# A change to a kernel

A Trainium2 kernel in raw Bass. Each change is traced through the code before it is run; then its result is given, and at the end why.

## The inputs

From the reference program:

~~~python
D_MODEL = 2048
BATCH = 1
SEQ = 512
DEPTH = 1
DEC_BATCH = 8
DEC_SEQ = 8
PAST_LEN = 4096
PAGE_SIZE = 128
CONV_DIM = D_MODEL
CONV_WIDTH = 3
GLA_HEADS = 4
GLA_DK_TOT = D_MODEL // 2
GLA_DV_TOT = D_MODEL
GLA_DK = GLA_DK_TOT // GLA_HEADS
GLA_DV = GLA_DV_TOT // GLA_HEADS
GLA_RANK = 16
GLA_TAU = 16.0
GLA_CHUNK = 64
NORM_EPS = 1e-6
SPLITS = (D_MODEL, D_MODEL, CONV_DIM, CONV_DIM, CONV_DIM, CONV_DIM,
          GLA_DK_TOT, GLA_DK_TOT, GLA_DV_TOT, GLA_DV_TOT, GLA_RANK)
IN_WIDTH = 2 * D_MODEL + 4 * CONV_DIM + 2 * GLA_DK_TOT + 2 * GLA_DV_TOT + GLA_RANK
kernel_name = "hybrid_shortconv_gla_step"
_drawn_inputs = setup_inputs
def setup_inputs(seed: int = 0) -> dict:
    key = jax.random.key(seed)
    ks = jax.random.split(key, 16)
    f32 = jnp.float32
    x_prompt = jax.random.normal(ks[0], (BATCH, SEQ, D_MODEL), f32)
    x_sample = jax.random.normal(ks[1], (DEC_BATCH, DEC_SEQ, D_MODEL), f32)
    state_conv = jax.random.normal(ks[2], (DEPTH, DEC_BATCH, CONV_WIDTH - 1, CONV_DIM), f32)
    state_gla = 0.5 * jax.random.normal(ks[3], (DEPTH, DEC_BATCH, GLA_HEADS, GLA_DK, GLA_DV), f32)
    norm_g = 1.0 + 0.02 * jax.random.normal(ks[4], (DEPTH, D_MODEL), f32)
    w_in = jax.random.normal(ks[5], (DEPTH, D_MODEL, IN_WIDTH), f32) * D_MODEL ** -0.5
    conv_w = jax.random.normal(ks[6], (DEPTH, CONV_WIDTH, CONV_DIM), f32) * CONV_WIDTH ** -0.5
    w_alpha2 = jax.random.normal(ks[7], (DEPTH, GLA_RANK, GLA_DK_TOT), f32) * GLA_RANK ** -0.5
    b_alpha = 0.01 * jax.random.normal(ks[8], (DEPTH, GLA_DK_TOT), f32)
    gla_norm_g = 1.0 + 0.02 * jax.random.normal(ks[9], (DEPTH, GLA_DV), f32)
    w_branch_a = jax.random.normal(ks[10], (DEPTH, CONV_DIM, D_MODEL), f32) * CONV_DIM ** -0.5
    w_branch_b = jax.random.normal(ks[11], (DEPTH, GLA_DV_TOT, D_MODEL), f32) * GLA_DV_TOT ** -0.5
    w_out = jax.random.normal(ks[12], (DEPTH, D_MODEL, D_MODEL), f32) * D_MODEL ** -0.5
    final_norm_g = 1.0 + 0.02 * jax.random.normal(ks[13], (D_MODEL,), f32)
    return {"x_prompt": x_prompt, "x_sample": x_sample, "state_conv": state_conv,
            "state_gla": state_gla, "norm_g": norm_g, "w_in": w_in, "conv_w": conv_w,
            "w_alpha2": w_alpha2, "b_alpha": b_alpha, "gla_norm_g": gla_norm_g,
            "w_branch_a": w_branch_a, "w_branch_b": w_branch_b, "w_out": w_out,
            "final_norm_g": final_norm_g}
def setup_inputs(seed=0):
    import zlib
    import numpy as np
    out = dict(_drawn_inputs(seed))
    spreads = {}
    factors = {'b_alpha': 8.0, 'gla_norm_g': 8.0, 'final_norm_g': 2.773}
    for name, (base, spread) in spreads.items():
        noise = np.random.default_rng([zlib.crc32(name.encode()), seed]).standard_normal(out[name].shape)
        drawn = base * np.exp(spread * noise) if base else spread * noise
        out[name] = __import__('jax').numpy.asarray(drawn.astype(out[name].dtype))
    for name, factor in factors.items():
        out[name] = (out[name] * factor).astype(out[name].dtype)
    return out
~~~

## The kernel

This version passes the check below. Parts that the changes do not touch are left out, as marked.

~~~python
from contextlib import ExitStack
import concourse.bass as bass
from concourse import mybir
ALU = mybir.AluOpType
ACT = mybir.ActivationFunctionType
AX_X = mybir.AxisListType.X
F32 = mybir.dt.float32
F32R = mybir.dt.float32r
U8 = mybir.dt.uint8
P = 128
EPS = 1e-6
TAU = 16.0
# ... lines 13 to 45 left out
NPAIR = PAIR_C + PAIRS_O
# ... lines 47 to 57 left out
def hybrid_kernel(nc, x_prompt, x_sample, state_conv, state_gla, norm_g, w_in, conv_w, w_alpha2,
# ... lines 59 to 61 left out
    D = x_prompt.shape[2]
    TP = x_prompt.shape[1]
    NS, LS = x_sample.shape[0], x_sample.shape[1]
    TS = NS * LS
    T = TP + TS
    H, DK, DV = state_gla.shape[2:]
    RANK = w_alpha2.shape[1]
    KT = D // P
    NT = TP // P
    KK, VV = DK // P, DV // P
    CH = KT // H
    UNIT = KT * P
# ... lines 74 to 79 left out
    S0 = P - TS
    NB = NT + NS
    assert (KT, NT, KK, VV, CH, TS, RANK) == (16, 4, 2, 4, 4, 64, 16)
# ... lines 83 to 97 left out
    o_d = nc.dram_tensor("o_d", [KT, P, T], F32, kind="Internal").ap()
    c_d = nc.dram_tensor("c_d", [P, KT * 2 * NS + 64], F32, kind="Internal").ap()
    gate_d = nc.dram_tensor("gate_d", [2, KT, P, T], F32, kind="Internal").ap()
    ma_d = nc.dram_tensor("ma_d", [KT, P, T], F32, kind="Internal").ap()
# ... lines 102 to 105 left out
    with ctx:
# ... lines 107 to 109 left out
        ctx.enter_context(nc.sbuf_tensor("arena", [P, arena_bytes // 4], F32))
# ... lines 111 to 120 left out
        raw = [put(f"raw{n}", [P, UNIT], F32) for n in range(2)]
        w_hi = [put(f"w_hi{n}", [P, UNIT], F32R) for n in range(2)]
        w_lo = [put(f"w_lo{n}", [P, UNIT], F32R) for n in range(2)]
# ... lines 124 to 139 left out
        conv_state = nc.alloc_sbuf_tensor_at("conv_state", [P, KT, 2 * NS], F32, offset=gate_at)
        mix_at = cursor["at"]
        mix_tile = put("mix_tile", [P, 2, T], F32)
        u_row = nc.alloc_sbuf_tensor_at("u_row", [P, 2, TP + 2], F32, offset=mix_at)
# ... lines 144 to 149 left out
        pair = put("pair", [P, TS], F32)
# ... lines 151 to 155 left out
        act_y = put("act_y", [P, KT, 2, T], F32R)
        y_end = cursor["at"]
        y_f32 = nc.alloc_sbuf_tensor_at("y_f32", [P, KT, 2, T], F32, offset=y_at)
# ... lines 159 to 187 left out
        lr_t = put("lr_t", [P, T], F32)
# ... lines 189 to 195 left out
        q_pad = put("q_pad", [P, 2, KK, 2, TS // 2], F32)
# ... lines 197 to 201 left out
        sq_s = nc.alloc_sbuf_tensor_at("sq_s", [P, VV * TS], F32, offset=kd_one_at)
        assert VV * TS <= DK
# ... lines 204 to 224 left out
        sum_4, state_c = spare(3)[:, 0, :], spare(3)[:, 1, 0:KT * 2 * NS]
        tail_c, vec_c = spare(5)[:, 0, 0:KT * (2 * NS + 2)], spare(5)[:, 1, 0:64]
        tail_rows = [spare(6 + b // 2)[0:2 * NS + 2, b % 2, 0:2 * P] for b in range(4)]
        acc = [ctx.enter_context(nc.psum_tensor(f"acc{n}", [P, 1024], F32)) for n in range(2)]
        bank = ctx.enter_context(nc.psum_tensor("bank", [P, 4, 512], F32))
        A0 = 512 - HALF
        half_bank = [acc[1][:, n * 512:(n + 1) * 512] for n in range(2)]
        b_gram, b_chunk = acc[0][:, 0:512], [acc[0][:, 0:512], acc[0][:, 512:1024]]
        b_keys = b_chunk[1]
        b_out, b_smp = bank[:, 2, :], bank[:, 3, :]
        cbal, cconv, cgla = 0, 8, 8 + 3 * KT
        NVEC = cgla + VV
        G4 = 4
        NXT = (NT + 1) * (KT // G4)
        S = {}
# ... lines 240 to 247 left out
        hi_ready, lo_ready, code_done = sem("hi_ready"), sem("lo_ready"), sem("code_done")
# ... lines 249 to 252 left out
        xt_done, h_hi, h_lo = sem("xt_done"), sem("h_hi"), sem("h_lo")
        lr_saved, lr_split, w2_split, c_out = sem("lr_saved"), sem("lr_split"), sem("w2_split"), sem("c_out")
# ... lines 255 to 297 left out
        START = 1
# ... lines 299 to 319 left out
        def load_unit(sp, u, src, par):
            if u >= 2:
                wait_turn(sp, lo_ready, u - 1 + START)
            k, c = src.shape[1], src.shape[2]
            sp.dma_start(raw[par][:, :].rearrange("p (k c) -> p k c", k=k), src).then_inc(raw_in[par], 16)
        def round_hi(act, u, par, turns):
            act.wait_ge(raw_in[par], 16 * turns)
            if u == 2:
                act.wait_ge(code_done, 1)
            elif u > 2:
                act.wait_ge(half_done, 2 * (u - 2))
# ... lines 331 to 336 stand in the diff
        def y_of(k, b, j):
            return act_y[:, k, b, j * HALF:(j + 1) * HALF]
        def slot_of(slot, b, f32=False):
            if isinstance(slot, int):
                return (x_f32 if f32 else act_x)[:, slot, 1 - b, :, :]
# ... lines 342 to 349 left out
        def psum_of(u):
            if u % 2 == 0:
                return [bank[:, n, 0:HALF] for n in range(3)]
            return [bank[:, 3, 0:HALF], acc[0][:, 0:HALF], acc[0][:, 512:512 + HALF]]
# ... lines 354 to 415 left out
        def _(sp):
# ... lines 417 to 419 left out
            for t in range(1, NT):
                sp.dma_start(x_rows[:, t, :], x_prompt[0, t * P:(t + 1) * P, :]).then_inc(x_in[t], 16)
                if t == 2:
                    sp.wait_ge(zeroed, 1)
                    sp.dma_start(raw[0][:, :].rearrange("p (k c) -> p k c", k=KT)[:, :, 0:RANK],
                                 w_in_k[:, :, c_lr:c_lr + RANK]).then_inc(raw_in[0], 16)
            sp.dma_start(x_rows[0:TS, NT, :], xs_rows).then_inc(x_in[NT], 16)
# ... lines 427 to 468 left out
            for u in range(NPAIR):
# ... lines 470 to 472 left out
                if u == 0:
                    sp.wait_ge(lo_ready, U_O - 1 + START)
# ... lines 475 to 479 left out
                if u == 1:
                    sp.wait_ge(lo_ready, U_O + START)
# ... lines 482 to 495 left out
                if u == 0:
                    sp.wait_ge(lo_ready, U_O + START)
# ... lines 498 to 507 left out
        def _(pool):
            nc.gpsimd.memset(raw[0][:, :], 0.0).then_inc(zeroed, 1)
            pool.dma_start(vec_rows[cbal:cbal + 8, :], b_alpha[0].rearrange("(k p) -> k p", p=P)).then_inc(const_in, 16)
            pool.dma_start(vec_rows[cconv:cconv + 3 * KT, :],
# ... lines 512 to 514 left out
            pool.dma_start(conv_rows[:, :], state_conv[0].rearrange("s r d -> (s r) d")).then_inc(const_in, 16)
            for g in range(2):
                w = TS // 2
                for r in range(0, P, w):
                    pool.dma_start(seq_sel[r:r + w, g * (NS // 2):(g + 1) * (NS // 2)],
                                   const_f32[S0 + g * w:S0 + (g + 1) * w,
# ... lines 521 to 526 stand in the diff
                    pool.dma_start(w2_rows[r0:r0 + RANK, :], w_alpha2[0, :, i * DK:(i + 1) * DK]).then_inc(w2_in, 16)
            nc.gpsimd.memset(w2_rows[:, :], 0.0).then_inc(zeroed, 1)
            pool.wait_ge(zeroed, 2)
            pool.dma_start(reset[:, :], const_f32[:, P:P + T]).then_inc(reset_in, 16)
            load_w2(0)
            pool.wait_ge(cst_ready, 1)
            pool.dma_start(c_d[:, 0:KT * 2 * NS], conv_state[:, :, :].rearrange("p k r -> p (k r)")).then_inc(c_out, 16)
            pool.dma_start(c_d[:, KT * 2 * NS:], cvec[:, :]).then_inc(c_out, 16)
# ... lines 535 to 544 left out
            for h in range(NH):
# ... lines 546 to 567 left out
                if i is not None:
                    w = P if c < NT else TS
# ... lines 570 to 623 left out
            pool.dma_start(state_c, c_d[:, 0:KT * 2 * NS]).then_inc(c_in, 16)
            pool.dma_start(vec_c, c_d[:, KT * 2 * NS:]).then_inc(c_in, 16)
# ... lines 626 to 702 left out
            def load_rows(m):
                cols = slice(m * 2 * P, (m + 1) * 2 * P)
                at = rows_of(m, range(NT + 1))
                for dst, src in ((at[:, 0:NT, :], x_prompt[0].rearrange("(t p) c -> p t c", p=P)[:, :, cols]),
                                 (at[0:S0, NT, :], x_prompt[0, LAST:TP, cols]), (at[S0:P, NT, :], xs_rows[:, cols]),
# ... lines 708 to 730 left out
        MID = TP // 2
# ... lines 732 to 734 left out
        def half_parts(j):
            left = HALF - MID
            if j == 0:
                return (slice(0, MID), slice(0, MID)), (slice(MID, HALF), slice(TP - 1, TP - 1 - left, -1))
            return (slice(0, TP - HALF), slice(TP - 1 - left, MID - 1, -1)), (slice(TP - HALF, HALF), slice(TP, T))
        def queries(tokens, l, turned=False):
            if l == len(LEVELS):
                return tokens
            B = LEVELS[l]
            first = 0 if turned else B
            return tokens.rearrange("p (c n) -> p c n", n=2 * B)[:, :, first:first + B]
        def of_both(tile, l, keys, ref=False):
            B = LEVELS[l]
            at = (0 if keys else MID) + ((B - 1 if keys else B) if ref else 0)
            first = tile[:, at:at + 1]
            return bass.AP(tensor=first.tensor, offset=first.offset,
                           ap=[list(first.ap[0]), [2 * B, MID // (2 * B)],
                               [(MID + 1 if ref else MID + B) if keys else -(MID + 1) if ref else B - MID, 2],
                               [0 if ref else 1, B]])
        def blocks_of(tile, l, keys):
            B = LEVELS[l]
            return tile[:, 0 if keys else MID:MID if keys else TP].rearrange("p (c h n) -> p c h n", h=2, n=B)
        def row_blocks(g):
            W = TS // 2
            return [slice(r, r + W) for r in (S0 + g * W, g * W, P - (g + 1) * W, (1 - g) * W)]
        def prompt_blocks(t, n):
            return t[:, :, 0:TP].rearrange("p k (c n) -> p k c n", n=n)
# ... lines 762 to 769 stand in the diff
            def row_squares(t):
                n = P if t < NT else TS
                act.wait_ge(x_in[t], 16)
                if t:
                    act.wait_ge(sq_done, t)
                A(w_lo[1][0:n, :], x_rows[0:n, t, :], ACT.Square,
                  accum_out=stat[0:n, t:t + 1]).then_inc(sq_done, 1)
            def row_roots(first, last):
                act.wait_ge(sq_done, last + 1)
                A(stat[:, 16 + first:17 + last], stat[:, first:last + 1], ACT.Sqrt, bias=eps[:, :], scale=1.0 / D
# ... lines 780 to 786 left out
            act.wait_ge(eps_set, 1)
            A(stat[:, 40:41], eps[:, :], ACT.Sqrt)
            row_root(0)
            row_root(1)
            for t in range(NT + 1):
                if t == 1:
# ... lines 793 to 809 stand in the diff
                if p in (0, 3, 6):
                    act.wait_ge(piece_in[src][u % 2], 16 * (u // PER_BUF[src] + 1))
                else:
                    act.wait_ge(w_sum, sums_before(g))
                if g >= RING:
                    act.wait_ge(prod_done, g - RING + 1)
                A(ring_hi[g % RING][:, :], piece_of[src][u % 2][:, :], ACT.Copy).then_inc(part_hi, 1)
            def save_half(v):
# ... lines 818 to 828 left out
                elif n < 4:
                    if i and n + j == 0:
                        act.wait_ge(gram_done, NLEVEL * i)
                    for of, to in half_parts(j):
                        if n < 2:
                            ins = A(qk[:, 1, n, to], src[:, of], ACT.Copy)
                        else:
                            ins = A(qk[:, 0, n - 2, to], src[:, of], ACT.Copy, scale=DK ** -0.5)
                    ins.then_inc(half_saved, 1)
                else:
# ... lines 839 to 843 left out
                    for of, to in half_parts(j):
                        ins = A(mix_tile[:, m % 2, to], src[:, of], ACT.Copy)
                    ins.then_inc(half_saved, 1)
            def chunk_outputs(i, c):
# ... lines 848 to 858 left out
                A(o_c[:, c % 2, :, :], ap, ACT.Copy).then_inc(chunk_sq, 1)
            def root(h, i, c):
                w = P if c < NT else TS
# ... lines 862 to 865 left out
            def save_kd(i, n):
# ... lines 867 to 869 left out
                A(kd_rows[:, 2 * n:2 * n + 2, :], b_out, ACT.Copy).then_inc(kd_saved, 1)
            def save_keys(i):
# ... lines 872 to 874 left out
                A(kd_seq[:, :, :], b_keys.rearrange("p (g d) -> p g d", g=2), ACT.Copy).then_inc(key_hi, 1)
            def save_v(i, m):
# ... lines 877 to 879 left out
                two = bank[:, 0:2, :].rearrange("p b c -> p (b c)")
                A(v_rows[:, :, m * P:(m + 1) * P], two[:, 0:NCH * P].rearrange("p (t c) -> p t c", c=P), ACT.Copy
                  ).then_inc(v_saved, 1)
            def seq_values(i):
# ... lines 884 to 886 left out
                for g in range(2):
                    own, under, _, _ = row_blocks(g)
                    A(v2[own, g, :], v_rows[own, NT, :], ACT.Copy)
                    ins = A(v2[under, g, :], v_rows[own, NT, :], ACT.Copy)
                ins.then_inc(v2_hi, 1)
            def mask_keys(i, j):
# ... lines 893 to 897 left out
                A(kd_one[:, :], kd_seq[:, j // (NS // 2), :].bitcast(F32), ACT.Copy, scale=seq_sel[:, j:j + 1]
                  ).then_inc(kd_hi, 1)
            def level_exp(i, l):
                act.wait_ge(lvl_diff, i * len(LEVELS) + l + 1)
                B = LEVELS[l]
# ... lines 903 to 909 left out
            def abs_logits(i):
                act.wait_ge(logits, i + 1)
                for kk in range(KK):
                    b = cvec[:, i * KK + cbal + kk:i * KK + cbal + kk + 1]
                    A(dec[:, kk, 0:TP], (b_smp, b_out)[kk], ACT.Abs, bias=b)
                    ins = A(dec[:, kk, TP:T], b_gram[:, kk * TS:(kk + 1) * TS], ACT.Abs, bias=b)
# ... lines 916 to 930 left out
            for h in range(NH):
# ... lines 932 to 943 left out
                if i is not None:
                    act.wait_ge(seq_mm, i * NS + NS)
                    A(q_state[:, :], b_smp, ACT.Copy).then_inc(inter_saved, 1)
# ... lines 947 to 978 left out
                if h - NH in (-6, -5, -2, -1):
                    q = {-6: 0, -5: 1, -2: 2, -1: 3}[h - NH]
                    act.wait_ge(x_raw, q + 1)
                    A(act_x[:, q, 1, :, :], x_f32[:, q, 0, :, :], ACT.Copy).then_inc(x_hi, 1)
# ... lines 983 to 985 left out
            def save(u, b, dst, p):
                act.wait_ge(prod_done, NPROD * u + p + 1)
                A(dst[:, :], psum_of(u)[b], ACT.Copy).then_inc(part_saved, 1)
# ... lines 989 to 1005 left out
            def save_tails(r):
# ... lines 1007 to 1009 left out
                for b in range(4):
                    ins = A(tail_rows[b], acc[1][0:2 * NS + 2, b * 2 * P:(b + 1) * 2 * P], ACT.Copy)
                ins.then_inc(tail_saved, 1)
            def slice_hi(u, p):
                m = u - PAIR_B
                act.wait_ge(c_made, 2 * m + (1 if p == 4 else 2))
                A(high_at(p), made_at(m, p), ACT.Copy).then_inc(t_hi, 1)
            def rest_hi(n):
# ... lines 1018 to 1030 left out
                A(slot_of(SLOTS[3][p], 0)[:, k0:k1, :], src, ACT.Copy).then_inc(x_hi, 1)
# ... lines 1032 to 1040 left out
            def save_c21(u):
                act.wait_ge(prod_done, NPROD * u + NPROD)
                act.wait_ge(c11_read, u + 1)
                A(mix[u % 2][:, 1, 0:HALF], psum_of(u)[1], ACT.Copy, scale=-1.0).then_inc(c21_act, 1)
            for u in range(NPAIR):
                kind = kind_of(u)
                last = kind_of(u - 1) if u else "branch"
                for p in range(NPROD):
# ... lines 1049 to 1067 left out
                    if p == 0 and last == "c":
                        act.wait_ge(prod_done, NPROD * u)
                        A(c_tile[1][:, 0, :], psum_of(u - 1)[1], ACT.Copy).then_inc(c21_act, 1)
# ... lines 1071 to 1088 left out
                    for h, start in ((1, PAIR_A), (2, PAIR_B)):
                        q = SPLITS[h - 1].get(g - (start - 1) * NPROD)
                        if q is not None:
# ... lines 1092 to 1096 left out
                            A(slot_of(slot, 0), slot_of(slot, 1, True), ACT.Copy).then_inc(x_hi, 1)
                    m = u - PAIR_B
                    if 0 <= m < MADE and p == 5:
                        act.wait_ge(c11_read, u + 1)
                        A(slot_of(SLOTS[3][0], 0)[:, m, :], made_at(m, 0), ACT.Copy).then_inc(x_hi, 1)
# ... lines 1102 to 1117 left out
            def scale_row(t, count):
# ... lines 1119 to 1122 left out
                for _, part in parts_of_row(t):
                    ins = A(part, part, ACT.Copy, scale=stat[:, 24 + t:25 + t])
# ... lines 1125 to 1133 left out
            squares(L, LATE, 1, 2, L + 1, L + 2)
            scale_row(SCALED_BY_ACT[0], 1)
            root_out(LATE, 2)
            scale_row(SCALED_BY_ACT[1], 2)
        @block.tensor
# ... lines 1139 to 1146 stand in the diff
                return mm
            def stay_warm(n):
                for _ in range(n):
                    nc.tensor.transpose(bank[:, 0, 0:P], ident[:, :], ident[:, :])
            def turn_constants():
                pe.wait_ge(const_in, 16 * 13)
                nc.tensor.transpose(bank[:, 1, 256:256 + NVEC], vec_rows[0:NVEC, :], ident[0:NVEC, 0:NVEC])
                for k in range(KT):
                    tr = nc.tensor.transpose(bank[:, 1, k * 2 * NS:(k + 1) * 2 * NS], conv_rows[:, k * P:(k + 1) * P],
                                             ident[0:2 * NS, 0:2 * NS])
                tr.then_inc(cst_t, 1)
            pe.wait_ge(g_in, 16)
            pe.wait_ge(mean_set, 1)
            for b in range(4):
# ... lines 1161 to 1188 stand in the diff
                if i:
                    pe.wait_ge(lvl_merged, NLEVEL * i)
                    pe.wait_ge(kd_saved, 2 * i)
                    if i > 1:
                        pe.wait_ge(inter_saved, i - 1)
                        pe.wait_ge(ssq_ready, NCH * (i - 1))
                for kk in range(KK):
                    w = w2_r[:, kk * P:(kk + 1) * P]
                    nc.tensor.matmul((b_smp, b_out)[kk], w, lr_r[0:LR_END, 0:TP], start=True, stop=True)
                    mm = nc.tensor.matmul(b_gram[:, kk * TS:(kk + 1) * TS], w, lr_r[0:LR_END, TP:T],
                                          start=True, stop=True)
                mm.then_inc(logits, 1)
            def turn_kd(i, n):
# ... lines 1202 to 1208 left out
                for c in range(2):
                    t0 = (n * 2 + c) * P
                    for kk in range(KK):
                        o = (c * KK + kk) * P
                        tr = nc.tensor.transpose(b_out[:, o:o + P], mix_tile[:, kk, t0:t0 + P], ident[:, :])
                        if n == 0:
                            tr = nc.tensor.transpose(b_keys[:, o:o + P], dec[:, kk, c * P:(c + 1) * P], ident[:, :])
                tr.then_inc(kd_turned, 1)
            def turn_v(i, m):
# ... lines 1218 to 1222 left out
                two = bank[:, 0:2, :].rearrange("p b c -> p (b c)")
                for c in range(NCH):
                    t0 = c * P if c < NT else LAST
                    tr = nc.tensor.transpose(two[:, c * P:(c + 1) * P], mix_tile[:, m % 2, t0:t0 + P], ident[:, :])
                tr.then_inc(v_turned, 1)
            def level(i, l):
# ... lines 1229 to 1244 left out
                if l < len(LEVELS) and 2 * LEVELS[l] <= LS:
                    for kk in range(KK):
                        mm = nc.tensor.matmul(b_gram[:, G_S:G_S + TS // 2], dec[:, kk, LAST:T],
                                              queries(dec[:, kk, TP:T], l),
                                              start=(kk == 0), stop=(kk == KK - 1))
                if l == len(LEVELS) - 1:
                    for kk in range(KK):
                        mm = nc.tensor.matmul(b_gram[:, G_S + TS:G_S + 2 * TS], qk[:, 1, kk, LAST:T],
                                              qk[:, 0, kk, TP:T], start=(kk == 0), stop=(kk == KK - 1))
                mm.then_inc(gram_done, 1)
            def pair_queries(i, a):
# ... lines 1256 to 1262 left out
                for b in range(2):
                    for kk in range(KK):
                        r = (b * KK + kk) * (TS // 2)
                        nc.tensor.matmul(b_smp[r:r + TS // 2, :], q_pad[:, a % 2, kk, b, :], state_of(2 * a + b)[:, kk, :],
                                         start=(a == 0), stop=(a == NS // 2 - 1))
            def sample(i, j):
# ... lines 1269 to 1274 left out
                for kk in range(KK):
                    mm = nc.tensor.matmul(bank[:, kk, :], kd_one[:, kk * P:(kk + 1) * P],
# ... lines 1277 to 1303 left out
            def sample_outputs(i, v):
# ... lines 1305 to 1309 left out
                out = b_out[:, v * TS:(v + 1) * TS]
                nc.tensor.matmul(out, q_state[:, v * P:(v + 1) * P], pair[:, :], start=True, stop=False)
                mm = nc.tensor.matmul(out, v_rows[S0:P, NT, v * P:(v + 1) * P], scores[S0:P, TP:T],
# ... lines 1313 to 1315 left out
            def mean(h, i, c):
                w = P if c < NT else TS
                pe.wait_ge(ssq_ready, i * NCH + c + 1)
                pe.wait_ge(half_saved, h + 1)
                nc.tensor.matmul(half_bank[h % 2][:, HALF:HALF + w], mean_w[:, :], ssq[:, 0:w], start=True, stop=True
                                 ).then_inc(mean_mm, 1)
            for h in range(NH):
                u, j = U_BODY + h // 2, h % 2
                par = u % 2
# ... lines 1325 to 1331 stand in the diff
                if j == 0:
                    pe.wait_ge(lo_ready, u + 1 + START)
                i = head_at(h - 1, AT_CHUNK[NT])
# ... lines 1335 to 1340 stand in the diff
                mm.then_inc(half_done, 1)
                i = head_at(h, AT_LOGITS)
                if i is not None:
                    logits_of(i)
                if h == AT_MASKS:
                    pe.wait_ge(neg_part, 1)
                    pe.wait_ge(abs_done, 1)
                    for l in range(len(LEVELS)):
                        tr = nc.tensor.transpose(acc[0][:, l * P:(l + 1) * P], mask_stage[:, l * P:(l + 1) * P],
                                                 ident[:, :])
                    tr.then_inc(cst_t, 1)
# ... lines 1352 to 1373 left out
            def turn_tails(r):
# ... lines 1375 to 1379 left out
                for q in range(KH):
                    t = r * 4 + q % 4 + q // 4 * KH
                    tr = nc.tensor.transpose(acc[1][0:2 * NS + 2, q * P:(q + 1) * P],
                                             tail_c[:, t * (2 * NS + 2):(t + 1) * (2 * NS + 2)], ident[:, :])
                tr.then_inc(tail_turned, 1)
# ... lines 1385 to 1387 left out
            def turn_out(u, n):
# ... lines 1389 to 1397 left out
                for c in range(NT + 1):
                    tr = turned(u, n, c, acc[1][:, c * P:(c + 1) * P])
                tr.then_inc(out_turned, 1)
            def turn_early():
# ... lines 1402 to 1404 left out
                for n in range(2):
                    for c in EARLY:
                        o = (2 * EARLY.index(c) + n) * P
                        tr = turned(NPAIR - 1, n, c, acc[1][:, o:o + P])
                tr.then_inc(out_turned, 1)
                for c in LATE:
                    tr = turned(NPAIR - 1, 0, c, acc[1][:, (4 + c) * P:(5 + c) * P])
                tr.then_inc(out_turned, 1)
            def turn_late():
                pe.wait_ge(c11_read, NPAIR - 1)
                pe.wait_ge(*c21_done(NPAIR - 1))
                for c in LATE:
                    tr = turned(NPAIR - 1, 1, c, bank[:, 0, c * P:(c + 1) * P])
                tr.then_inc(out_turned, 1)
# ... lines 1419 to 1474 left out
        def _(dve):
            V = nc.vector
            dve.sem_inc(lo_ready, START)
# ... lines 1478 to 1500 left out
            def spread_g(b):
                dve.wait_ge(g_spread, b + 1)
                V.tensor_scalar(g_rows[:, b * 512:(b + 1) * 512], bank[:, b, :], float(DV), None, ALU.mult
# ... lines 1504 to 1506 left out
            def scale_rows(t):
                n = P if t < NT else TS
# ... lines 1509 to 1520 left out
            for t in range(NT + 1):
                if t == 1:
                    dve.wait_ge(hi_ready, 1)
                    lr_w = w_hi[0][:, :].rearrange("p (k c) -> p k c", k=KT)
                    V.tensor_tensor(lr_w[:, :, LR_LO:LR_LO + RANK],
                                    raw[0][:, :].rearrange("p (k c) -> p k c", k=KT)[:, :, 0:RANK],
                                    lr_w[:, :, 0:RANK].bitcast(F32), ALU.subtract).then_inc(lo_ready, 1)
                if t < NT:
                    scale_rows(t + 1)
                n = P if t < NT else TS
# ... lines 1531 to 1540 stand in the diff
            V.tensor_scalar(cvec[:, NVEC:NVEC + VV], cvec[:, cgla:cgla + VV], -1.0, None, ALU.mult)
# ... lines 1542 to 1548 stand in the diff
            low, high = (slice(r, r + RANK) for r in LR_ROWS[2:])
            link(V.tensor_copy(scores[code, :], lr_t[code, :]))
            link(V.tensor_copy(lr_r[0:LR_END, :], lr_t[0:LR_END, :]))
            V.tensor_copy(lr_r[high, :], lr_r[code, :].bitcast(F32))
            V.tensor_tensor(lr_r[low, :], scores[code, :], lr_r[code, :].bitcast(F32), ALU.subtract
                            ).then_inc(lr_split, 1)
            def split_w2(i):
# ... lines 1556 to 1559 left out
                V.tensor_tensor(w2_r[high, :], w2_rows[high, :], w2_r[high, :].bitcast(F32), ALU.subtract
                                ).then_inc(w2_split, 1)
            split_w2(0)
            def split_lo(g):
                u, p = g // NPROD, g % NPROD
                dve.wait_ge(part_hi, g + 1)
                V.tensor_tensor(ring_lo[g % RING][:, :], piece_of[SOURCE[p]][u % 2][:, :],
                                ring_hi[g % RING][:, :].bitcast(F32), ALU.subtract).then_inc(part_lo, 1)
            def add_pieces(g):
# ... lines 1569 to 1579 left out
                if p == 4:
                    ins = V.tensor_tensor(a21, a11, a22, ALU.subtract)
# ... lines 1582 to 1586 left out
            def h_diff(q, a, b, step):
                low, high = x_f32[:, q, 0, :, :], x_f32[:, q, 1, :, :]
                if step == 0:
                    link(V.tensor_tensor(low, h_of(*a, 1), h_of(*b, 1), ALU.subtract))
                if step == 1:
                    link(V.tensor_tensor(high, h_of(*a, 0), h_of(*b, 0), ALU.subtract))
# ... lines 1593 to 1595 left out
            def h_neg(q, t, b, step):
                low = x_f32[:, q, 0, :, :]
                if step == 0:
                    link(V.scalar_tensor_tensor(out=low, in0=x_f32[:, t, 0, :, :], scalar=-1.0, in1=h_of(*b, 0),
                                                op0=ALU.mult, op1=ALU.subtract))
                if step == 1:
                    link(V.tensor_tensor(low, low, h_of(*b, 1), ALU.subtract))
                    dve.sem_inc(x_raw, 1)
            def x_low(q):
                V.tensor_tensor(act_x[:, q, 0, :, :], x_f32[:, q, 0, :, :], act_x[:, q, 1, :, :].bitcast(F32),
                                ALU.subtract).then_inc(x_lo, 1)
            def level_diff(i, l):
                if l == 0:
                    dve.wait_ge(kd_turned, 2 * i + 1)
                B = LEVELS[l]
                if l:
                    dve.wait_ge(gram_done, i * NLEVEL + l)
                for kk in range(KK):
                    for keys in (True, False):
                        ins = V.tensor_tensor(blocks_of(dec[:, kk], l, keys), of_both(cum[:, kk], l, keys),
                                              of_both(cum[:, kk], l, keys, True), ALU.subtract)
                    if 2 * B <= LS:
                        c = sample_blocks(cum, 2 * B)[:, kk]
                        ref = c[:, :, B - 1:B].to_broadcast(list(c.shape))
                        ins = V.tensor_tensor(sample_blocks(dec, 2 * B)[:, kk], c, ref, ALU.subtract)
                ins.then_inc(lvl_diff, 1)
            def level_mult(i, l):
                B = LEVELS[l]
# ... lines 1624 to 1626 left out
                for kk in range(KK):
# ... lines 1628 to 1630 left out
                    if 2 * B <= LS:
                        for half in range(2):
                            a, b = (t[:, kk, TP:T].rearrange("p (c n) -> p c n", n=2 * B)[:, :, half * B:(half + 1) * B]
# ... lines 1634 to 1636 left out
            def level_merge(i, l):
                if l == 0:
                    if i:
                        dve.wait_ge(chunk_mm, (i - 1) * NCH + NT)
                    link(V.memset(scores[:, 0:TP], 0.0))
                if l == 3:
                    if i:
                        dve.wait_ge(chunk_mm, i * NCH)
                    link(V.memset(scores[:, TP:T], 0.0))
# ... lines 1646 to 1654 left out
                if l < len(LEVELS) and 2 * LEVELS[l] <= LS:
                    ins = V.copy_predicated(queries(scores[S0:P, TP:T], l), queries(masks[S0:P, l, S0:P], l),
                                            b_gram[S0:P, G_S:G_S + TS // 2].rearrange("p (c n) -> p c n", n=LEVELS[l]))
                if l == len(LEVELS) - 1:
                    link(ins)
                    ins = V.copy_predicated(scores[S0:P, TP:T], masks[S0:P, l + 1, S0:P],
                                            b_gram[S0:P, G_S + TS:G_S + 2 * TS])
                ins.then_inc(lvl_merged, 1)
            def sample_update(i, j):
                dve.wait_ge(seq_mm, i * NS + j + 1)
                for kk in range(KK):
                    st = state_of(j)[:, kk, :]
                    V.scalar_tensor_tensor(out=st, in0=st, scalar=decay_end[:, kk, NT + j:NT + j + 1],
                                           in1=bank[:, kk, :], op0=ALU.mult, op1=ALU.add).then_inc(seq_upd, 1)
            def pad_queries(i, a):
# ... lines 1670 to 1676 left out
                two = qe[:, :, TP + 2 * a * LS:TP + 2 * (a + 1) * LS].rearrange("p k (b c) -> p k b c", b=2)
                V.tensor_copy(q_pad[:, a % 2, :, :, a * LS:(a + 1) * LS], two).then_inc(q_set, 1)
            def key_parts(i):
                dve.wait_ge(key_hi, i + 1)
                V.tensor_tensor(kd_seq[0:S0, :, :], b_keys[0:S0, :].rearrange("p (g d) -> p g d", g=2),
                                kd_seq[0:S0, :, :].bitcast(F32), ALU.subtract).then_inc(seq_kd, 1)
            def seq_values(i):
                dve.wait_ge(v2_hi, i + 1)
                for g in range(2):
                    own, _, by_lo, by_lo2 = row_blocks(g)
                    for rows in (by_lo, by_lo2):
                        ins = V.tensor_tensor(v2[rows, g, :], v_rows[own, NT, :], v2[own, g, :].bitcast(F32),
                                              ALU.subtract)
# ... lines 1690 to 1703 left out
            def sum_squares(i, c):
# ... lines 1705 to 1710 left out
                else:
                    w = TS
# ... lines 1713 to 1715 left out
                    o_s = o_c[:, 0, :, 0:TS]
                    link(V.tensor_copy(o_s, b_out[:, 0:VV * TS].rearrange("p (v t) -> p v t", v=VV)))
                    link(V.tensor_tensor(sq, o_s, o_s, ALU.mult))
                V.tensor_reduce(ssq[:, 0:w], sq.rearrange("p v t -> p t v"), AX_X, ALU.add).then_inc(ssq_ready, 1)
            def normalise(h, i, c):
                w = P if c < NT else TS
# ... lines 1722 to 1727 left out
            def neg_logits(i):
                dve.wait_ge(abs_done, i + 1)
                for kk in range(KK):
                    b = cvec[:, i * KK + cbal + kk:i * KK + cbal + kk + 1]
                    V.tensor_scalar(cum[:, kk, 0:TP], (b_smp, b_out)[kk], b, 0.0, ALU.add, ALU.min)
                    ins = V.tensor_scalar(cum[:, kk, TP:T], b_gram[:, kk * TS:(kk + 1) * TS], b, 0.0, ALU.add, ALU.min)
                ins.then_inc(neg_part, 1)
            def log_decays(i):
                dve.wait_ge(neg_part, i + 1)
                dve.wait_ge(soft_part, i + 1)
                link(V.tensor_tensor(dec[:, :, :], cum[:, :, :], dec[:, :, :], ALU.subtract))
                if i == 0:
                    dve.wait_ge(reset_in, 16)
                for kk in range(KK):
                    for of, to in ((slice(0, MID), slice(0, MID)), (slice(MID, TP), slice(TP - 1, MID - 1, -1)),
                                   (slice(TP, T), slice(TP, T))):
                        ins = V.tensor_tensor_scan(cum[:, kk, to], reset[:, of], dec[:, kk, of], 0.0, ALU.mult, ALU.add)
                ins.then_inc(cum_ready, 1)
            def key_diff(i):
# ... lines 1747 to 1750 left out
                for t0, t1, w, last in ((0, MID, P, P - 1), (MID, TP, P, 0), (TP, T, LS, LS - 1)):
                    for kk in range(KK):
                        c, to = (t[:, kk, t0:t1].rearrange("p (c n) -> p c n", n=w) for t in (cum, mix_tile))
                        ins = V.tensor_tensor(to, c, c[:, :, last:last + 1].to_broadcast(list(c.shape)), ALU.subtract)
                ins.then_inc(kd_diff, 1)
            def decay_keys(i):
                dve.wait_ge(kd_exp, i + 1)
                dve.wait_ge(half_saved, NHALF * i + 4)
                for kk in range(KK):
                    both = [t.rearrange("p (g o t) -> p g o t", g=2, o=1).to_broadcast([P, 2, 4, TS // 2])
                            for t in (mix_tile[:, kk, TP:T], qk[:, 1, kk, TP:T])]
                    V.tensor_tensor(dec[:, kk, 0:2 * P].rearrange("p (g o t) -> p g o t", g=2, o=4), *both, ALU.mult)
                V.tensor_tensor(mix_tile[:, :, 0:TP], mix_tile[:, :, 0:TP], qk[:, 1, :, 0:TP], ALU.mult
                                ).then_inc(kd_ready, 1)
            def all_masks():
                dve.wait_ge(cst_t, 2)
                staged, n = mask_stage[:, :].rearrange("p (l t) -> p l t", t=P), len(LEVELS)
                link(V.tensor_tensor(masks[:, 0:n, :], staged[:, 0:n, :],
                                     acc[0][:, 0:n * P].rearrange("p (l t) -> p l t", t=P), ALU.add))
# ... lines 1770 to 2067 left out
            def first_slice_lo(m):
                dve.wait_ge(x_hi, 4 + 2 * NPROD + m + 1)
                slot = SLOTS[3][0]
                V.tensor_tensor(slot_of(slot, 1)[:, m, :], made_at(m, 0), slot_of(slot, 0)[:, m, :].bitcast(F32),
                                ALU.subtract).then_inc(x_lo, 1)
            def rest_lo(n):
# ... lines 2074 to 2079 left out
                V.tensor_tensor(slot_of(slot, 1)[:, k0:k1, :], src, slot_of(slot, 0)[:, k0:k1, :].bitcast(F32),
                                ALU.subtract).then_inc(x_lo, 1)
# ... lines 2082 to 2108 left out
            first = {"c": conv_c, "x": conv_x, "b": conv_b, "g": close_add, "o": close_add, "ga": gates, "gb": gates}
            dve.wait_ge(half_saved, NH)
            V.memset(u_row[:, :, 0:2], 0.0)
            for u in range(NPAIR):
                kind = kind_of(u)
                last = kind_of(u - 1) if u else "branch"
                for p in range(NPROD):
# ... lines 2116 to 2145 left out
                    for h, start in ((1, PAIR_A), (2, PAIR_B)):
                        q = SPLITS[h - 1].get(g - (start - 1) * NPROD)
                        if q is not None:
                            slot = SLOTS[h][0 if q in AHEAD[h - 1] else q]
                            dve.wait_ge(x_hi, split_count(h - 1, q))
                            V.tensor_tensor(slot_of(slot, 1), slot_of(slot, 1, True), slot_of(slot, 0).bitcast(F32),
                                            ALU.subtract).then_inc(x_lo, 1)
# ... lines 2153 to 2245 left out
~~~

## The check

Each version is built for the chip and then run in the instruction-level simulator with its race detector on. The run must end, and the outputs must be finite and agree with the reference within bounds. A version can fail by a data race, a semaphore race, a deadlock, NaN or inf, wrong values, a read of memory that it has not written, or a refusal by the build. The simulator fills memory that was never written with NaN and refuses most reads of bytes that still belong to an earlier tile.

## Change 1, to the kernel above

~~~diff
--- before.py
+++ after.py
@@ -331,6 +331,8 @@
             nc.scalar.activation(w_hi[par][:, :], raw[par][:, :], ACT.Copy).then_inc(hi_ready, 1)
         def subtract_lo(dve, u, par):
             dve.wait_ge(hi_ready, u + 1)
+            if u == 2:
+                dve.wait_ge(lo_ready, u + START)
             nc.vector.tensor_tensor(w_lo[par][:, :], raw[par][:, :], w_hi[par][:, :].bitcast(F32),
                                     ALU.subtract).then_inc(lo_ready, 1)
         PASSES = ((0, 0), (0, 1), (1, 0))
@@ -521,6 +523,10 @@
                                              P + T + g * (NS // 2):P + T + (g + 1) * (NS // 2)]).then_inc(const_in, 16)
             pool.dma_start(mask_stage, const_f32[:, P + T + NS:P + T + NS + NLEVEL * P]).then_inc(const_in, 16)
             pool.wait_ge(const_in, 16 * 13)
+            pool.wait_ge(hi_ready, 2)
+            pool.wait_ge(lo_ready, 1 + START)
+            nc.gpsimd.tensor_tensor(w_lo[1][:, :], raw[1][:, :], w_hi[1][:, :].bitcast(F32), ALU.subtract
+                                    ).then_inc(lo_ready, 1)
             pool.wait_ge(xt_done, NXT)
             def load_w2(i):
                 for r0 in LR_ROWS:
@@ -762,8 +768,15 @@
         def sample_blocks(t, n):
             return t[:, :, TP:T].rearrange("p k (c n) -> p k c n", n=n)
         def lr_parts(h):
-            prompt = bank[:, 2:4, :].rearrange("p b (q h t) -> p (b q) h t", q=2, h=2)
-            return prompt[:, :, h, :], bank[:, 0, h * TS:(h + 1) * TS]
+            first = bank[:, 2:4, :].rearrange("p b (q h t) -> p (b q) h t", q=2, h=2)
+            w = P + TS
+            return first[:, 0:NT - 1, h, :], bank[:, 0, h * w:(h + 1) * w]
+        def lr_halves():
+            return lr_t[:, 0:TP - P].rearrange("p (c t) -> p c t", c=NT - 1), lr_t[:, TP - P:T]
+        def turned_group(t, g, n):
+            if t == NT and g == 2:
+                return bank[:, 0, 0:G4 * n]
+            return acc[g // 2][:, g % 2 * 512:g % 2 * 512 + G4 * n]
         @block.scalar
         def _(act):
             A = nc.scalar.activation
@@ -793,17 +806,16 @@
                     round_hi(act, 0, 0, 1)
                 if t + 2 <= NT:
                     row_root(t + 2)
-                if t == NT:
+                if t == NT - 1:
                     round_hi(act, 1, 1, 1)
                 n = P if t < NT else TS
                 for g in range(KT // G4):
                     act.wait_ge(xt_done, t * (KT // G4) + g + 1)
                     A(act_y[:, g * G4:(g + 1) * G4, 0, t * P:t * P + n],
-                      acc[g // 2][:, g % 2 * 512:g % 2 * 512 + G4 * n].rearrange("p (k t) -> p k t", k=G4),
-                      ACT.Copy).then_inc(h_hi, 1)
+                      turned_group(t, g, n).rearrange("p (k t) -> p k t", k=G4), ACT.Copy).then_inc(h_hi, 1)
             act.wait_ge(code_done, 1)
-            A(lr_t[:, 0:TP].rearrange("p (c t) -> p c t", c=NT), lr_parts(0)[0], ACT.Copy)
-            A(lr_t[:, TP:T], lr_parts(0)[1], ACT.Copy).then_inc(lr_saved, 1)
+            A(lr_halves()[0], lr_parts(0)[0], ACT.Copy)
+            A(lr_halves()[1], lr_parts(0)[1], ACT.Copy).then_inc(lr_saved, 1)
             def split_hi(g):
                 u, p = g // NPROD, g % NPROD
                 src = SOURCE[p]
@@ -1139,8 +1151,8 @@
         def _(pe):
             pe.wait_ge(ident_in, 16)
             def forget_code(t):
-                n = P if t < NT else TS
-                out = bank[:, 2 + t // 2, t % 2 * 256:t % 2 * 256 + 2 * n] if t < NT else bank[:, 0, 0:2 * n]
+                n = P if t < NT - 1 else P + TS
+                out = bank[:, 2 + t // 2, t % 2 * 256:t % 2 * 256 + 2 * n] if t < NT - 1 else bank[:, 0, 0:2 * n]
                 for k in range(KT):
                     mm = nc.tensor.matmul(out, w_hi[0][:, k * P:(k + 1) * P],
                                           act_y[:, k, :, t * P:t * P + n], start=(k == 0), stop=(k == KT - 1))
@@ -1161,28 +1173,25 @@
                 nc.tensor.matmul(bank[:, b, :], mean_w[0:1, :], g_rows[0:1, b * 512:(b + 1) * 512], start=True, stop=True
                                  ).then_inc(g_spread, 1)
             pe.wait_ge(g_set, 4)
-            WARM = (10, 8, 8, 8, 0)
+            WARM = (10, 8, 8, 0, 0)
             for t in range(NT + 1):
                 n = P if t < NT else TS
                 stay_warm(WARM[t])
+                if t == NT - 1:
+                    turn_constants()
                 pe.wait_ge(x_scaled, t + 1)
                 for g in range(KT // G4):
                     if t:
                         pe.wait_ge(h_lo, (t - 1) * (KT // G4) + g + 1)
                     for k in range(G4):
-                        o = g % 2 * 512 + k * n
-                        tr = nc.tensor.transpose(acc[g // 2][:, o:o + n],
+                        tr = nc.tensor.transpose(turned_group(t, g, n)[:, k * n:(k + 1) * n],
                                                  x_rows[0:n, t, (g * G4 + k) * P:(g * G4 + k + 1) * P],
                                                  ident[0:n, 0:n])
                     tr.then_inc(xt_done, 1)
                 if t == 1:
                     pe.wait_ge(lo_ready, 1 + START)
-                if t:
+                if 0 < t < NT:
                     forget_code(t - 1)
-                if t == NT - 1:
-                    turn_constants()
-            pe.wait_ge(h_lo, NXT)
-            forget_code(NT).then_inc(code_done, 1)
             def logits_of(i):
                 pe.wait_ge(w2_split, i + 1)
                 pe.wait_ge(lr_split, 1)
@@ -1325,7 +1334,7 @@
                 if h >= 2:
                     pe.wait_ge(half_saved, h - 1)
                 else:
-                    pe.wait_ge(h_lo, NXT)
+                    pe.wait_ge(h_lo, (NT - 1) * (KT // G4) + 3 if h == 0 else NXT)
                 i, c = bit_at(h - 2, AT_MEAN)
                 if i is not None:
                     pe.wait_ge(o_ready, i * NCH + c + 1)
@@ -1335,6 +1344,9 @@
                 for k in range(KT):
                     if i is not None and k % 2 and k < 2 * VV:
                         sample_outputs(i, k // 2)
+                    if h == 0 and k == 6:
+                        pe.wait_ge(h_lo, NXT)
+                        forget_code(NT - 1).then_inc(code_done, 1)
                     for n, (a, b) in enumerate(PASSES):
                         mm = nc.tensor.matmul(half_bank[h % 2][:, 0:HALF], (w_hi, w_lo)[a][par][:, k * P:(k + 1) * P],
                                               y_of(k, b, j), start=(k == 0 and n == 0), stop=(k == KT - 1 and n == 2))
@@ -1531,10 +1543,8 @@
                 for g in range(KT // G4):
                     dve.wait_ge(h_hi, t * (KT // G4) + g + 1)
                     hk = act_y[:, g * G4:(g + 1) * G4, :, t * P:t * P + n]
-                    V.tensor_tensor(hk[:, :, 1, :],
-                                    acc[g // 2][:, g % 2 * 512:g % 2 * 512 + G4 * n].rearrange("p (k t) -> p k t", k=G4),
+                    V.tensor_tensor(hk[:, :, 1, :], turned_group(t, g, n).rearrange("p (k t) -> p k t", k=G4),
                                     hk[:, :, 0, :].bitcast(F32), ALU.subtract).then_inc(h_lo, 1)
-            subtract_lo(dve, 1, 1)
             dve.wait_ge(const_in, 16 * 13)
             dve.wait_ge(cst_t, 1)
             link(V.tensor_copy(cvec[:, 0:NVEC], bank[:, 1, 256:256 + NVEC]))
@@ -1542,7 +1552,7 @@
             V.tensor_copy(conv_state[:, :, :].rearrange("p k r -> p (k r)"), bank[:, 1, 0:KT * 2 * NS]
                           ).then_inc(cst_ready, 1)
             dve.wait_ge(lr_saved, 1)
-            lr_p, lr_s = lr_t[:, 0:TP].rearrange("p (c t) -> p c t", c=NT), lr_t[:, TP:T]
+            lr_p, lr_s = lr_halves()
             V.tensor_tensor(lr_p, lr_p, lr_parts(1)[0], ALU.add)
             link(V.tensor_tensor(lr_s, lr_s, lr_parts(1)[1], ALU.add))
             code = slice(0, RANK)
~~~

### Trace

1. Hunks in order.
- `subtract_lo`: unit 2 also waits `lo_ready >= u + START` = 3.
- Pool: waits `hi_ready` 2 and `lo_ready` 2, writes `w_lo[1]` from `raw[1]`, `w_hi[1]`, increments `lo_ready`.
- `lr_parts`, `lr_halves`: three prompt blocks in banks 2 and 3, then 192 tokens in bank 0; `turned_group` sends t=4, g=2 to `bank[:, 0, 0:256]`.
- ACT: `round_hi(act, 1, 1, 1)` moves from t=4 to t=3; copies use the new helpers.
- `forget_code(3)` now covers 192 tokens, into `bank[:, 0, 0:384]`.
- PE: `WARM[3]` = 0; `turn_constants` moves to the start of t=3; `forget_code` runs in the loop for t=1..3; the last call and `code_done` leave.
- h=0 waits `h_lo` 15 instead of 20; at h=0, k=6 PE waits `h_lo` 20 and runs `forget_code(3)`.
- DVE: reads through `turned_group`; `subtract_lo(dve, 1, 1)` removed; `lr_halves` used.

2. Numbers. P=128, TS=64, TP=512, T=576, NT=4, KT//G4=4, NXT=20. `HALF` is defined in left-out lines; `y_of` covers T in two halves, so HALF = 288. `half_bank[0]` is `acc[1][:, 0:512]`, `half_bank[1]` is `acc[1][:, 512:1024]`.

3. `lo_ready`. Increments: DVE START gives 1, the DVE subtract at t=1 gives 2, Pool gives 3, `subtract_lo` of unit 2 gives 4. Can another increment meet a wait? Pool waits for 2 before it increments, so 2 comes only from DVE. Unit 2 waits for 3 before its subtract is issued, so 3 comes only from Pool. Later units follow on DVE behind `hi_ready`. PE at h=0, with u = 1, waits `u + 1 + START` = 3, which is the Pool write of `w_lo[1]`. `U_BODY` is left out; par=1 fits unit 1 being the first body unit. `load_unit` for u=3 waits `lo_ready` 3, which is Pool's read of `raw[1]` finished. The counts keep one meaning each.

4. Pool's operands. All three are SBUF, 128 partitions by 2048 elements, the same starts; GpSimd touches no PSUM. The output is F32R. The Trainium skill does not say whether a GpSimd compute instruction may write float32r; this remains a build risk that the printed lines do not decide. Reads: `raw[1]` landed before `round_hi` (wait on `raw_in[1]`), and `hi_ready` 2 is the completion of that copy into `w_hi[1]`.

5. Earlier writers of `w_lo[1]`. `row_squares` uses it as scratch. `row_root(t + 2)` at t=2 is the last row (row 4), and `row_roots` waits `sq_done`. `round_hi(act, 1, ...)` at t=3 follows on ACT, and Pool waits for it. The body of `row_root` is left out; if it squares and roots the same row, the scratch writes are complete before `hi_ready` 2. Closed on that reading.

6. `round_hi` at t=3 waits `raw_in[1]` 16. The issue of that load is left out; `load_unit` has no wait for u<2. Whether `raw[1]` or `w_hi[1]` alias `x_rows` or `g_rows` is also left out and is not guessed.

7. `turn_constants` at the start of t=3 writes bank 1. Bank 1 was last read by `spread_g`, covered by `pe.wait_ge(g_set, 4)`. It waits `const_in` 208, issued by Pool before its new waits. No cycle: Pool's DMAs precede `hi_ready` 2.

8. Bank 0 before the body. `stay_warm` at t=0..2 writes `bank[:, 0, 0:128]`; none at t=3, 4. At t=4, g=2 PE transposes into columns 0:256 and increments `xt_done` to 19. ACT reads after `xt_done` 19, DVE after `h_hi` 19, giving `h_lo` 19. `forget_code(3)` overwrites 0:384 after `h_lo` 20. It reads `act_y` tokens 384:576, all written by `h_lo` 20. Shape: 2 × 192 = 384 columns, inside one bank. Ordered.

9. h=0 with `h_lo` 15. The last use of `acc[1][:, 0:512]` as a transpose target is now t=3, g=2, whose DVE read is increment 3·4+2+1 = 15; ACT's read precedes it through `h_hi`. So the write to `half_bank[0]` is safe. The moving operand is tokens 0:288, rows t=0..2, complete at `h_lo` 12. Meanwhile ACT and DVE read t=4 groups: `acc[0]` both banks, bank 0, and `acc[1][:, 512:768]`. All are banks other than `acc[1][:, 0:512]`. No collision. At t=4 the waits run 13, 14, 15, 16; g=3 writes `acc[1]` second bank after 16, the reader of t=3, g=3. h=1 waits 20 before writing that bank.

10. Interleaved accumulation. `forget_code(3)` starts a group in bank 0 in the middle of the `half_bank[0]` group. By the Trainium skill, "PSUM — Partial Sum Buffer", a first matmul clears the written-bits only in its own 2 KiB bank, so the open group in `acc[1]` keeps its bits. `mm` is reassigned in the `PASSES` loop, so `half_done` still rides the last matmul. `forget_code(0)` and `(1)` share bank 2 sequentially, each finished before the next starts; data stay.

11. `code_done`. The same page states that matmuls complete in program order, so the increment on the last matmul of `forget_code(3)` also covers calls 0..2. ACT reads bank 2, bank 3 and bank 0 after it. `round_hi` u=2 waits `code_done` before it overwrites `w_hi[0]`. Cycle? `code_done` needs `h_lo` 20 (DVE loop, no later dependency) and `lo_ready` 3 (Pool, needing `hi_ready` 2 from ACT at t=3, ahead of ACT's `code_done` wait). Pool's `xt_done` 20 wait comes after its subtract; PE's t=4 transposes do not need Pool's subtract. No cycle. DVE's `scale_rows(4)` at t=3 precedes them as before.

12. `lr` layout. `first` splits banks 2 and 3 into four 256-column blocks of (h, t) with t=128; `0:NT - 1` takes the three written ones, matching offsets bank 2 at 0, bank 2 at 256, bank 3 at 0. The fourth block is no longer written and no longer read. In bank 0 the output order is (hi/lo, token) with 192 tokens: h=0 at 0:192, h=1 at 192:384, as `h * w` gives. Destinations: `lr_t[:, 0:384]` as 3 × 128 and `lr_t[:, 384:576]`. Shapes agree. DVE reads the banks after `lr_saved`, so not together with ACT.

13. Later writers of banks 0, 2, 3. `logits_of` writes banks 2 and 3 after `lr_split`, which follows DVE's adds through `link`. Bank 0 is next written by `turn_v` or `sample`, whose waits are left out; they come after the logits chain in head order, and the earlier version also read bank 0 at this same point of DVE's stream.

14. Waits removed. `subtract_lo(dve, 1, 1)` took `hi_ready` 2 off DVE; no printed DVE instruction that follows reads `w_hi[1]`, and the unit 2 wait restores ordering. The `h_lo` 20 wait moved with `forget_code`. DVE's read of bank 1 still waits `cst_t` 1. Pool's neighbours are a wait and the `memset` of `w2_rows`, still behind `xt_done` 20; an alias of `w2_rows` is not shown.

15. Weighing. No printed line gives a race, a cycle or a wrong index. The riskiest new access is the h=0 write to `half_bank[0]` during the t=4 reads, closed by `pe.wait_ge(h_lo, (NT - 1) * (KT // G4) + 3 ...)` together with the move of g=2 to bank 0. Remaining risks are the float32r output on GpSimd and aliases in left-out lines. The forecast is a pass.

Verdict before the run: it passes the check (chance of passing: 72 in 100).

### Result

The version passed the check. It also gave the right result on a Trainium2 chip.

## Why change 1 passed

A near version failed with a data race:

~~~text
PsumBankConflict: PSUM bank conflict (core 0): Activation READ(acc0) and the earlier PE WRITE(acc0) both use PSUM bank 0, partitions 0-31, and nothing orders them: the earlier instruction is PE instruction #167 and engine Activation is only synchronized with PE instructions through #163.
Prior Instruction I-5842 :  PE Matmult out=[dt.float32@acc0_set+448:[[1024, 128], [1, 64]]] in=[dt.float32@ident_67_set:[[128, 64], [1, 64]], dt.float32@x_rows_93_set+9088:[[10240, 64], [1, 128]]] start_tensor_calc=True stop_tensor_calc=True is_transpose=True tile_size=(64, 128) tile_position=(0, 0)  update:S[xt_done]++1
[cut]
~~~

From that version to this one:

~~~diff
--- before.py
+++ after.py
@@ -775,6 +775,6 @@
             return lr_t[:, 0:TP - P].rearrange("p (c t) -> p c t", c=NT - 1), lr_t[:, TP - P:T]
         def turned_group(t, g, n):
-            if t == NT:
-                return acc[0][:, g * G4 * n:(g + 1) * G4 * n]
+            if t == NT and g == 2:
+                return bank[:, 0, 0:G4 * n]
             return acc[g // 2][:, g % 2 * 512:g % 2 * 512 + G4 * n]
         @block.scalar
@@ -1183,5 +1183,5 @@
                 for g in range(KT // G4):
                     if t:
-                        pe.wait_ge(h_lo, (t - 1) * (KT // G4) + (g if t < NT else g // 2) + 1)
+                        pe.wait_ge(h_lo, (t - 1) * (KT // G4) + g + 1)
                     for k in range(G4):
                         tr = nc.tensor.transpose(turned_group(t, g, n)[:, k * n:(k + 1) * n],
~~~

The tightest place is the last row group, t=4, where PE transposes run while ScalarE and VectorE drain earlier groups and the h=0 matmuls then start in `half_bank[0]`, `acc[1][:, 0:512]`. The deciding rule is in the Trainium skill, "PSUM — Partial Sum Buffer": two engines on one bank and quadrant collide even at disjoint columns. The message applies the same rule.

`turned_group` keeps one group per bank at t=4: `acc[0]` columns 0:256, `acc[0]` 512:768, `bank[:, 0, 0:G4 * n]`, `acc[1]` 512:768. The line `if t == NT and g == 2` frees `half_bank[0]` early without sharing a bank.

The near version returned `acc[0][:, g * G4 * n:(g + 1) * G4 * n]`. With n=64, groups 0 and 1 lay at 0:256 and 256:512 of one bank. The prior instruction I-5842 writes `acc0_set+448`, 64 columns: 256 + 3·64, so g=1, k=3; its source offset 9088 = 4·2048 + 7·128 agrees. The reader is not printed; it is likely ScalarE's copy of group 0, which waits only `xt_done` 17. PE #163 and #167 lie four transposes apart, one group. PE's wait there, `h_lo` 13, concerns t=3 and orders nothing against that copy. That version on a chip: not run.

The trace in hindsight. Steps 8 and 9 decided it: each t=4 group has its own bank, `h_lo` 15 frees `half_bank[0]`, and `h_lo` 20 frees bank 0 for `forget_code(3)`. The counts 15, 16, 19, 20 and 384 recount correctly. Step 8 did not name what orders the t=4, g=2 write after bank 0's earlier reader: `pe.wait_ge(g_set, 4)`.

Steps 2 (`HALF`), 3 (`U_BODY`), 5 (`row_root`), 6 and 13 rested on left-out lines. The build and the chip run settle step 4's doubt about a float32r output on GpSimd for this instruction; the race detector's pass settles the alias doubts for the check.

To carry over. When a change moves transpose or matmul targets inside PSUM, map every group to its 2 KiB bank (512 fp32 columns) and check that no group is written while another engine may still read a different group in that bank; disjoint columns give no protection.
